# A change to a kernel

A Trainium2 kernel in raw Bass. Each change is traced through the code before it is run; then its result is given, and at the end why.

## The inputs

From the reference program:

~~~python
D_MODEL = 1024
BATCH = 1
SEQ = 128
DEPTH = 2
DEC_BATCH = 1
DEC_SEQ = 1024
PAST_LEN = 128
GRID_W = 64
HEAD_DIM = 64
N_EVEN = (DEPTH + 1) // 2
N_ODD = DEPTH // 2
Q_BLOCK = 128
A_HEADS = D_MODEL // 128
A_KV_HEADS = A_HEADS // 4
A_WINDOW = 128
A_BLOCK = 128
ROPE_BASE = 10000.0
HY_CH = D_MODEL // 2
HY_ORDER = 2
HY_SHORT = 3
HY_EMB = 33
HY_FILT_W = 64
HY_FAST_DECAY = 0.3
HY_SLOW_DECAY = 1.5
HY_DECAY_TARGET = 1e-2
HY_SHIFT = 0.05
C_HEADS = D_MODEL // 128
C_SHORT = 3
C_CHUNK = 64
D_HEADS = D_MODEL // 128
NA_KH_MAX = 8
NA_KW = 16
N_EXPERTS = 16
EC_CAPACITY = 2
MOE_D_FF = D_MODEL
EPS = 1e-6
NEG_INF = -1e30
A_Q_W = A_HEADS * HEAD_DIM
A_KV_W = A_KV_HEADS * HEAD_DIM
EVEN_IN = A_Q_W + 2 * A_KV_W + 3 * HY_CH
EVEN_MIX = A_Q_W + HY_CH
C_W = C_HEADS * HEAD_DIM
D_W = D_HEADS * HEAD_DIM
ODD_IN = 4 * C_W + 4 * C_HEADS + 3 * D_W
ODD_MIX = C_W + D_W
kernel_name = 'hybrid_diffusion_trunk_step'
~~~

The reference program's inputs, by name, type and shape:

~~~text
x_prompt: float32 [1, 128, 1024]
x_sample: float32 [1, 1024, 1024]
cache_attn_k: float32 [1, 1, 128, 2, 64]
cache_attn_v: float32 [1, 1, 128, 2, 64]
state_delta: float32 [1, 1, 2, 8, 64, 64]
cache_na_k: float32 [1, 1, 128, 8, 64]
cache_na_v: float32 [1, 1, 128, 8, 64]
c: float32 [1, 1024]
c_ctx: float32 [1024]
w_ada: float32 [2, 1024, 6144]
b_ada: float32 [2, 6144]
norm_mix: float32 [2, 1024]
norm_ffn: float32 [2, 1024]
norm_final: float32 [1024]
even_w_in: float32 [1, 1024, 2304]
even_w_out: float32 [1, 1024, 1024]
attn_sink: float32 [1, 8]
hy_conv_w: float32 [1, 3, 1536]
hy_conv_b: float32 [1, 1536]
hy_w1: float32 [1, 33, 64]
hy_b1: float32 [1, 64]
hy_w2: float32 [1, 64, 64]
hy_b2: float32 [1, 64]
hy_w3: float32 [1, 64, 2048]
hy_freq: float32 [1, 64]
hy_skip: float32 [1, 2, 512]
odd_w_in: float32 [1, 1024, 3616]
odd_w_out: float32 [1, 1024, 1024]
gdn_conv_w: float32 [1, 3, 1536]
gdn_a_log: float32 [1, 2, 8]
gdn_dt_bias: float32 [1, 2, 8]
gdn_norm: float32 [1, 64]
na_rpb: float32 [1, 8, 15, 31]
moe_router: float32 [2, 1024, 16]
moe_w_gate: float32 [2, 16, 1024, 1024]
moe_w_up: float32 [2, 16, 1024, 1024]
moe_w_down: float32 [2, 16, 1024, 1024]
~~~

## The kernel

This version passes the check below. Parts that the changes do not touch are left out, as marked.

~~~python
import math
from contextlib import ExitStack
import numpy as np
import concourse.bass as bass
from concourse import mybir
F32 = mybir.dt.float32
U32 = mybir.dt.uint32
F32R = mybir.dt.float32r
ALU = mybir.AluOpType
ACT = mybir.ActivationFunctionType
AX = mybir.AxisListType
P = 128
D = 1024
KD = D // P
TS = 1024
# ... lines 16 to 24 left out
MIX = 512
# ... lines 26 to 35 left out
    def __init__(self, eng, sem, base=0):
        self.eng, self.sem, self.base, self.n = eng, sem, base, 0
# ... lines 38 to 59 left out
    def sb(self, name, shape, dt=F32):
        return self.ctx.enter_context(self.nc.sbuf_tensor(f"{self.name}_{name}", shape, dt))
    def ps(self, name, shape, dt=F32):
        return self.ctx.enter_context(self.nc.psum_tensor(f"{self.name}_{name}", shape, dt))
    def sem(self, name):
        self.sems.append(self.ctx.enter_context(self.nc.semaphore(f"{self.name}_{name}")))
        return self.sems[-1]
# ... lines 67 to 76 left out
def side_by_side(nc, cond, panels, outs, done):
    for k in range(KD):
        for q, (panel, out) in enumerate(zip(panels, outs)):
# ... lines 80 to 106 left out
        for at, width, _ in token_groups():
# ... lines 108 to 121 left out
        at, width, _ = token_groups()[group]
# ... lines 123 to 130 left out
        for at, width, _ in token_groups():
# ... lines 132 to 150 left out
def load_x(sp, io, x, sems, source, only=None):
# ... lines 152 to 155 left out
def three_passes(nc, out, lhs, rhs, ks, first=True, last=True):
    passes = [(k, a, b) for k in ks for a, b in ((0, 0), (0, 1), (1, 0))]
    for n, (k, a, b) in enumerate(passes):
# ... lines 159 to 162 left out
def project(nc, io, keep, l, spare=None):
# ... lines 164 to 179 left out
    with Stage(nc, f"proj{l}") as s:
# ... lines 181 to 277 left out
        def _(pe):
# ... lines 279 to 289 left out
            for p, (_, width) in enumerate(panels):
# ... lines 291 to 319 left out
        def _(act):
# ... lines 321 to 329 left out
            def take_rows(n):
# ... lines 331 to 333 left out
                nc.scalar.activation(out[n % 4][:], banks[n % 6][:, 0:tmw], ACT.Copy).then_inc(tm_done, 1)
            for t in range(3):
                root(t)
            for t in range(NT):
                act.wait_ge(taken, 2 * t + 2)
                nc.scalar.activation(hT_high[:, :, t * P:(t + 1) * P], hT_raw[t % 2][:], ACT.Copy).then_inc(hT_up, 1)
# ... lines 340 to 347 left out
            for c in range(CC):
                if c >= 2:
                    act.wait_ge(zf_done, c - 1)
                for g in range(3):
                    act.wait_ge(mm_done, n + 1)
                    for lo, hi, to in ((g * TG, min((g + 1) * TG, TS), 1), (max(g * TG, TS), (g + 1) * TG, 2)):
                        if lo < hi:
                            ins = nc.scalar.activation(z[c % 2][:, lo + to:hi + to], banks[n % 6][:, lo - g * TG:hi - g * TG], ACT.Copy)
# ... lines 356 to 485 left out
def attention_units(nc, io, keep, plan, m):
# ... lines 487 to 495 left out
    order = list(range(ready[0])) + [NT] + list(steady.values())
# ... lines 497 to 500 left out
    with Stage(nc, f"attnrun{l}") as s:
# ... lines 502 to 552 left out
        def turn_keys(pe, n):
            i = order.index(n)
# ... lines 555 to 568 left out
        def turn_queries(pe, n):
            i = order.index(n)
# ... lines 571 to 668 left out
        def _(pe):
            for n in order[:ready[0] + 1]:
# ... lines 671 to 700 left out
            if even:
                pe.wait_ge(m_taken, MG)
                for i, rows in enumerate((64, 96)):
# ... lines 704 to 706 left out
        def _(dve):
# ... lines 708 to 753 left out
            def take_keys(n):
                i = order.index(n)
# ... lines 756 to 769 left out
            for n in order[:ready[0] + 1]:
# ... lines 771 to 799 left out
        def _(act):
# ... lines 801 to 811 left out
            def take_probs(u):
# ... lines 813 to 816 left out
                nc.scalar.activation(pT[:, u % 4, 0:n], pt[u % RT][:, 0:n], ACT.Copy).then_inc(pT_done, 1)
            def take_sums(g):
# ... lines 819 to 821 left out
                nc.scalar.activation(rT[:], pn[0:8, 0, :], ACT.Copy).then_inc(rT_done, 1)
            def take_spread(g):
# ... lines 824 to 826 left out
                nc.scalar.activation(spread[:], pn[:], ACT.Copy).then_inc(spread_done, 1)
            def take_queries(n):
                act.wait_ge(q_turned, order.index(n) + (n < NT and order.index(n) <= ready[0] or 0))
                nc.scalar.activation(QT[:, :, n * P:(n + 1) * P], pn[:], ACT.Copy, scale=HD ** -0.5).then_inc(q_taken, 1)
# ... lines 831 to 833 left out
            else:
                nc.scalar.activation(m["bias_mid"][:, 4:8, 1:8, :], m["bias"][:, 4:8, 3:10, :], ACT.Copy).then_inc(mid_set, 1)
            for n in order[:ready[0]]:
# ... lines 837 to 841 left out
            for p in range(NPR):
# ... lines 843 to 855 left out
                if not even and p == 8:
                    act.wait_ge(bb_in, 16)
                    nc.scalar.activation(neg_bb[:], bb[:], ACT.Copy, scale=-1.0)
# ... lines 859 to 862 left out
                if p - 1 in m_pairs:
# ... lines 864 to 867 left out
                    for q in range(4):
                        ins = nc.scalar.activation(m_part[:, q * MW:(q + 1) * MW], m_bank(q), ACT.Copy)
# ... lines 870 to 872 left out
        def solve_blocks(pool):
# ... lines 874 to 893 left out
            for j in range(BASE - 1):
                c, i = j + 1, BASE - 1 - j
                prod = E_small[:].rearrange("p t i c -> p (t i c)")[:, 0:NT * c * i].rearrange("p (t c i) -> p t c i", t=NT, c=c)
                link(nc.gpsimd.tensor_tensor(prod, Y[:, :, 0:c, j:j + 1].broadcast_to([P, NT, c, i]),
                                             M[:, :, c:BASE, j].unsqueeze(2).broadcast_to([P, NT, c, i]), ALU.mult))
                link(nc.gpsimd.tensor_tensor(Y[:, :, 0:c, c:BASE], Y[:, :, 0:c, c:BASE], prod, ALU.add))
# ... lines 900 to 931 left out
        def _(sp):
            for i, n in enumerate(list(range(ready[0])) + [NT] + list(range(ready[0], NT))):
# ... lines 934 to 957 left out
            for g, (t, _, _) in enumerate(groups):
# ... lines 959 to 976 left out
def modulation_and_filters(nc, io, keep):
    FW = 64
    QUARTERS = FIRST // BANK
    with Stage(nc, "front") as s:
# ... lines 981 to 1013 left out
        sp_ = s.ps("sum", [P, 2, MIX])
# ... lines 1015 to 1023 left out
        dft_done, act_done, dve_done, ones_set = s.sem("dft_done"), s.sem("act_done"), s.sem("dve_done"), s.sem("ones_set")
# ... lines 1025 to 1032 left out
        def _(sp):
            sp.dma_start(feats[0:33, :], io["feats"]).then_inc(mlp_in, 16)
            sp.dma_start(w1[:], io["hy_w1"][0]).then_inc(mlp_in, 16)
            for half in range(2):
                sp.dma_start(w2[:, half, :], io["hy_w2"][0]).then_inc(mlp_in, 16)
                for i, n in enumerate(("hy_b1", "hy_b2", "hy_freq")):
# ... lines 1039 to 1066 left out
        def _(pe):
# ... lines 1068 to 1105 left out
            for t in range(NT):
                for o in range(2):
                    if t:
                        pe.wait_ge(ab_done, 2 * t + o - 1)
                    for j, rows_of in enumerate((slice(0, FW), slice(FW, P))):
# ... lines 1111 to 1127 left out
            for n, (q, o, cs) in enumerate(jobs):
# ... lines 1129 to 1140 left out
                mm.then_inc(dft_done, 1)
        @blk.scalar
        def _(act):
# ... lines 1144 to 1146 left out
            for n, g in enumerate(("norm_mix", "norm_ffn")):
# ... lines 1148 to 1182 left out
            for n, (q, o, cs) in enumerate(jobs):
                m = n // 2
                even_taps, odd_taps = hp[:, 2 * (n % 2), :], hp[:, 2 * (n % 2) + 1, :]
                act.wait_ge(dft_done, n + 1)
                if q == 8:
# ... lines 1188 to 1190 left out
                    nc.scalar.activation(turned_q[:, n % 2, :], even_taps, ACT.Copy).then_inc(act_done, 1)
# ... lines 1192 to 1194 left out
                ins = nc.scalar.activation(phases[m % 2][:, :, cs, 1, :], by_chunk(even_taps), ACT.Copy)
                if cs == 0:
                    if m:
                        act.wait_ge(dve_done, m)
                    for i in range(2):
                        ins = nc.scalar.activation(turned_q[:, i, :], odd_taps, ACT.Copy, scale=twist[:, q, i:i + 1])
# ... lines 1201 to 1212 left out
        def _(dve):
# ... lines 1214 to 1227 left out
            for j, op in enumerate((ALU.add, ALU.subtract)):
                half = slice(FW * j, FW * (j + 1))
                nc.vector.tensor_tensor(w3_mix[half], w3[half, 0], w3[half, 1], op).then_inc(w3_mixed, 1)
            reduce(1)
            dve.wait_ge(win_in, 32)
            dve.wait_ge(sin_done, 2)
            def take_larger(t):
                dve.wait_ge(abs_parts, t + 1)
                nc.vector.tensor_tensor(larger[t % 2], larger[t % 2], abs_diff, ALU.max).then_inc(abs_done, 1)
            for t in range(NT):
                if t == NTS:
                    take_larger(t - 1)
                    dve.wait_ge(abs_done, t)
                wa, wb = win[:, t, :], win_b[:, t // NTS, :]
                for o in range(2):
                    dve.wait_ge(h_done, 4 * t + 2 * o + 2)
                    cut = slice(o * MIX, (o + 1) * MIX)
                    if t in ENDS:
                        nc.vector.tensor_tensor(A[:, o, :], hp[:, o, :], wa, ALU.mult)
                        nc.vector.tensor_tensor(B[:, o, :], hp[:, 2 + o, :], wb, ALU.mult).then_inc(ab_done, 1)
                    else:
                        nc.vector.tensor_tensor(taps[:, t, 0, cut], hp[:, o, :], wa, ALU.mult)
                        nc.vector.tensor_tensor(taps[:, t, 1, cut], hp[:, 2 + o, :], wa, ALU.mult).then_inc(ab_done, 1)
                if t in ENDS:
                    dve.wait_ge(ab_done, 2 * t + 2)
                    a, b = A.rearrange("p o c -> p (o c)"), B.rearrange("p o c -> p (o c)")
                    nc.vector.tensor_tensor(taps[:, t, 0, :], a, b, ALU.add)
                    nc.vector.tensor_tensor(taps[:, t, 1, :], a, b, ALU.subtract).then_inc(taps_done, 1)
                if t and t not in ENDS:
                    take_larger(t - 1)
                if t == 1:
                    dve.wait_ge(small_in, 16 * 6)
                    dve.wait_ge(row_mm, QUARTERS)
                    for q in range(QUARTERS):
                        at = slice(q * BANK, (q + 1) * BANK)
                        nc.vector.tensor_tensor(rows[:, at], bk[1][32 * q:32 * q + 2, :], rows[:, at], ALU.add).then_inc(row_done, 1)
            take_larger(NTS)
            dve.wait_ge(taps_done, len(ENDS))
            take_sums(dve, 0)
            take_sums(dve, 1)
            dve.wait_ge(gain_done, 1)
            dve.wait_ge(turned, 2)
            coefficients(nc, keep, 0, 0, bk[0], 0, 2 * KD)
            dve.wait_ge(cf_in, 80)
            for m in range(PAIRS):
                q, dst = m // 2, phases[m % 2]
                cos, sin, minus_sin = (twist[:, q, i:i + 1] for i in range(3))
                dve.wait_ge(dft_done, 2 * m + 2)
                dve.wait_ge(act_done, 2 * m + 1)
                by_sin, (cos_r, sin_r) = by_chunk(hp[:, 3, :]), (by_chunk(turned_q[:, i, :]) for i in range(2))
                nc.vector.scalar_tensor_tensor(dst[:, :, 0, 2, :], by_sin, minus_sin, cos_r, ALU.mult, ALU.add)
                nc.vector.scalar_tensor_tensor(dst[:, :, 0, 0, :], by_sin, sin, cos_r, ALU.mult, ALU.add)
                nc.vector.scalar_tensor_tensor(dst[:, :, 1, 2, :], by_sin, cos, sin_r, ALU.mult, ALU.add)
                nc.vector.scalar_tensor_tensor(dst[:, :, 1, 0, :], by_sin, cos, sin_r, ALU.mult, ALU.subtract).then_inc(dve_done, 1)
class Signal:
    def __init__(self, i):
        self.i = i
        self.L = (TS, TP)[i]
        self.at = (0, TS)[i]
        self.half = self.L // 2
        self.rows = min(self.half, P)
        self.nt = self.half // self.rows
        self.ft = self.L // P
        self.phases = (2, 1)[i]
def hyena_signals(nc, io, keep):
    NCH = MIX // P
    HC = MIX // 2
    SPECS = 4
    sample, prompt = Signal(0), Signal(1)
    blocks = [(g, o, h) for o in range(2) for g in (sample, prompt) for h in range(2)]
    S0A, S0B, P0A, P0B, S1A, S1B, P1A, P1B = range(8)
    with Stage(nc, "hyena") as s:
        u_of = [s.sb("u", [P, NCH, TS]), s.sb("u_prompt", [P, NCH, TP])]
        eo_of = [s.sb("eo", [P, NCH, 2, TS // 2]), s.sb("eo_prompt", [P, NCH, 2, TP // 2])]
        eoT_of = [s.sb("eoT", [P, 4, 2, MIX]), s.sb("eoT_prompt", [P, 1, 2, MIX])]
        Y_of = [s.sb("Y", [P, 4, 2, 2, MIX]), s.sb("Y_prompt", [P, 1, 2, 1, MIX])]
        gate = s.sb("gate", [P, 2, TS])
        fwd = s.sb("fwd", [P, 2, 2, TS // 2])
        bwd = s.sb("bwd", [P, 2, 4, TS // 4])
        fwd_p = s.sb("fwd_p", [64, 2, P])
# ... lines 1308 to 1313 stand in the diff
        turn_banks = [s.ps(f"turn{i}", [P, BANK]) for i in range(2)]
        freq_banks = [s.ps(f"freq{i}", [P, 2, HC]) for i in range(2)]
# ... lines 1316 to 1322 stand in the diff
            s.sem(n) for n in ("folded", "turned", "turn_taken", "dft_done", "prod_done", "y_done", "inv_done", "odd_done", "conv_step", "u_done"))
        u_out = s.sem("u_out")
        blk = s.block()
        turn0 = [sum(2 * g.nt for g, _, _ in blocks[:b]) for b in range(9)]
        freq0 = [sum(g.ft for g, _, _ in blocks[:b]) for b in range(9)]
        three = lambda i: spec[i][:].rearrange("p (s v c) -> p s v c", s=2, v=3)
        two = lambda i: spec[i][:, 0:2 * HC].rearrange("p (s c) -> p s c", s=2)
        both = lambda i: prod[:, i].rearrange("p y k s r c -> p (y k s r c)")[:, 0:4 * HC].rearrange("p (k s c) -> p k s c", k=2, s=2)
        in_time = lambda a, g: a.rearrange("p (j r) -> p r j", r=g.phases)
# ... lines 1332 to 1337 stand in the diff
        def _(sp):
            def u_load(i, h):
                at, L = ((0, TS), (TS, TP))[i]
                for c in (2 * h, 2 * h + 1):
                    sp.dma_start(u_of[i][:, c, :], io["conv"][0][c * P:(c + 1) * P, at:at + L]).then_inc(u_in[i][h], 16)
            def fwd_load(f):
                for i in range(2):
                    sp.dma_start(fwd[:, i, :, f * P:(f + 1) * P],
                                 io["sig_dft"][i].rearrange("(t p) f -> p t f", p=P)[:, :, f * P:(f + 1) * P]).then_inc(fwd_in[f], 16)
            def spec_load(b, fs):
                g, o, h = blocks[b]
                for f in fs:
# ... lines 1350 to 1355 stand in the diff
                        sp.dma_start(two(n % SPECS), io["spec_p"][:, o, :, h * HC:(h + 1) * HC]).then_inc(spec_in[n % SPECS], 16)
            def gate_load(i):
                g, o, h = blocks[i // 2]
                if i >= 2:
                    sp.wait_ge(u_done, i - 1)
                row = MIX * (1 + o) + channels(i // 2)[i % 2] * P
                sp.dma_start(gate[:, i % 2, 0:g.L], io["conv"][0][row:row + P, g.at:g.at + g.L]).then_inc(gate_in[i % 2], 16)
            def result_out(i):
                g, _, _ = blocks[i // 2]
                c = channels(i // 2)[i % 2]
                sp.wait_ge(u_done, i + 1)
                sp.dma_start(io["mixT"][0][MIX + c * P:MIX + (c + 1) * P, g.at:g.at + g.L], u_of[g.i][:, c, :]).then_inc(u_out, 16)
            u_load(0, 0)
            fwd_load(0)
            spec_load(S0A, range(0, 2))
            u_load(0, 1)
            fwd_load(1)
            spec_load(S0A, range(2, 4))
            for f in range(2, 4):
                fwd_load(f)
            for h in range(2):
                u_load(1, h)
                sp.dma_start(fwd_p[:, h], io["sig_dft_p"][h]).then_inc(fwd_p_in, 16)
            spec_load(S0A, range(4, 8))
            for i in range(2):
                sp.dma_start(bwd_p[:, i], io["sig_idft_p"][i]).then_inc(bwd_in, 16)
                sp.dma_start(bwd[:, i], io["sig_idft"][i].rearrange("(t p) n -> p t n", p=P)).then_inc(bwd_in, 16)
                sp.dma_start(skip[:, i], io["hy_skip"][0, i].rearrange("(c p) -> p c", p=P), allow_slow_non_contiguous=True).then_inc(bwd_in, 16)
            gate_load(0)
            gate_load(1)
            spec_load(S0B, range(8))
            spec_load(P0A, range(1))
            spec_load(P0B, range(1))
            spec_load(S1A, range(0, 2))
            gate_load(2)
            gate_load(3)
            spec_load(S1A, range(2, 4))
            gate_load(4)
            gate_load(5)
            spec_load(S1A, range(4, 8))
            gate_load(6)
            gate_load(7)
            spec_load(S1B, range(0, 4))
            gate_load(8)
            gate_load(9)
            spec_load(S1B, range(4, 8))
            spec_load(P1A, range(1))
            spec_load(P1B, range(1))
            for i in range(8, 16):
                result_out(i)
                if i + 2 < 16:
                    gate_load(i + 2)
            sp.wait_ge(u_out, 16 * 2 * NCH)
        @blk.tensor
        def _(pe):
            def turn(b):
                g, _, _ = blocks[b]
                pe.wait_ge(folded, 2 * (b + 1))
                for t in range(g.nt):
                    for part in range(2):
                        n = turn0[b] + 2 * t + part
                        if n >= 2:
                            pe.wait_ge(turn_taken, n - 1)
                        for j, c in enumerate(channels(b)):
                            mm = nc.tensor.transpose(turn_banks[n % 2][0:g.rows, j * P:(j + 1) * P], eo_of[g.i][:, c, part, t * g.rows:(t + 1) * g.rows], keep.ident[:])
                        mm.then_inc(turned, 1)
            def forward(b, fs):
                g, o, h = blocks[b]
                pe.wait_ge(turn_taken, turn0[b + 1])
                for f in fs:
                    n = freq0[b] + f
                    if g.i == 0 and o == 0 and h == 0:
                        pe.wait_ge(fwd_in[f // 2], 32)
                    if g.i == 1 and o == 0 and h == 0:
# ... lines 1430 to 1435 stand in the diff
                            continue
                        chunk = slice(h * HC + f % 2 * P, h * HC + f % 2 * P + P)
                        for t in range(2):
                            mm = nc.tensor.matmul(freq_banks[n % 2][:, cs, :], fwd[:, cs, t, f // 2 * P:(f // 2 + 1) * P], eoT_of[0][:, t::2, cs, chunk], start=t == 0, stop=t == 1)
                    mm.then_inc(dft_done, 1)
            def backward(b, js):
                g, _, _ = blocks[b]
                pe.wait_ge(y_done, 2 * freq0[b + 1])
                if b == 0:
                    pe.wait_ge(bwd_in, 96)
                for j in js:
                    i, c = 2 * b + j, channels(b)[j]
                    if i >= 2:
                        pe.wait_ge(conv_done, 3 * (i - 1) - 1)
                    width, tiles = g.half // g.phases, g.ft // g.phases
                    for cs in range(2):
                        for r in range(g.phases):
                            for f in range(tiles):
                                rhs = bwd[:, cs, f, :] if g.i == 0 else bwd_p[:, cs, :]
                                mm = nc.tensor.matmul(time_banks[i % 2][:, cs, r * width:(r + 1) * width], Y_of[g.i][:, f, cs, r, c * P:(c + 1) * P], rhs, start=f == 0, stop=f == tiles - 1)
                    mm.then_inc(inv_done, 1)
            turn(S0A)
            forward(S0A, range(0, 6))
            turn(S0B)
            forward(S0A, range(6, 8))
            forward(S0B, range(0, 6))
            turn(P0A)
            turn(P0B)
            forward(S0B, range(6, 8))
            backward(S0A, (0, 1))
            forward(P0A, range(1))
            forward(P0B, range(1))
            backward(S0B, (0,))
            turn(S1A)
            backward(S0B, (1,))
            forward(S1A, range(0, 6))
            turn(S1B)
            forward(S1A, range(6, 8))
            backward(P0A, (0, 1))
            backward(P0B, (0, 1))
            forward(S1B, range(0, 6))
            turn(P1A)
            turn(P1B)
            forward(S1B, range(6, 8))
            backward(S1A, (0, 1))
            forward(P1A, range(1))
            forward(P1B, range(1))
            backward(S1B, (0, 1))
            backward(P1A, (0, 1))
            backward(P1B, (0, 1))
        @blk.scalar
        def _(act):
            def take_turned(b):
                g, _, h = blocks[b]
                for n in range(turn0[b], turn0[b + 1]):
# ... lines 1491 to 1496 stand in the diff
                    i, at = 2 * b + j, 4 * o + channels(b)[j]
                    act.wait_ge(inv_done, i + 1)
                    if i >= 2:
# ... lines 1500 to 1517 stand in the diff
        def _(dve):
            def fold(b):
                g, o, h = blocks[b]
                n, u, eo = g.half, u_of[g.i], eo_of[g.i]
                if o == 0:
                    dve.wait_ge(u_in[g.i][h], 32)
                else:
                    dve.wait_ge(u_done, 2 * (b - 4) + 2)
                    dve.wait_ge(turned, turn0[b - 3])
                for c in channels(b):
                    later, earlier = in_time(u[:, c, n:2 * n], g), in_time(u[:, c, 0:n], g)[:, :, ::-1]
                    nc.vector.tensor_tensor(by_phase(eo[:, c, 0, :], g), later, earlier, ALU.add)
                    nc.vector.tensor_tensor(by_phase(eo[:, c, 1, :], g), later, earlier, ALU.subtract).then_inc(folded, 1)
            def multiply(b, fs):
                g = blocks[b][0]
                for f in fs:
                    n = freq0[b] + f
                    dve.wait_ge(dft_done, n + 1)
                    dve.wait_ge(spec_in[n % SPECS], 16 * (n // SPECS + 1))
                    if n >= 2:
                        dve.wait_ge(y_done, 2 * (n - 1))
                    orders = (slice(None), slice(None, None, -1))
                    if g.i:
                        for k, order in enumerate(orders):
# ... lines 1542 to 1548 stand in the diff
                    dve.wait_ge(prod_done, 2 * n + 2)
                    a = prod[:, n % 2, 0].rearrange("p k s r c -> p (k s) r c")
                    nc.vector.tensor_tensor(a[:, :, 0, :], a[:, :, 0, :], a[:, :, 1, :], ALU.add).then_inc(summed, 1)
            def convolve(b, js):
                g, o, _ = blocks[b]
                h, L, u = g.half, g.L, u_of[g.i]
                for j in js:
                    i, c = 2 * b + j, channels(b)[j]
                    at = 4 * o + c
                    scale, even, odds = keep.tap_scale[:, g.i, at:at + 1], by_phase(time_banks[i % 2][:, 0, 0:h], g), by_phase(odd[:, i % 2, 0:h], g)
                    dve.wait_ge(odd_done, i + 1)
                    if b == 0:
                        dve.wait_ge(bwd_in, 96)
                    nc.vector.scalar_tensor_tensor(in_time(conv[:, h:2 * h], g), even, scale, odds, ALU.mult, ALU.add).then_inc(conv_done, 1)
                    nc.vector.scalar_tensor_tensor(in_time(conv[:, 0:h], g)[:, :, ::-1], even, scale, odds, ALU.mult, ALU.subtract).then_inc(conv_done, 1)
                    dve.wait_ge(conv_done, 3 * i + 2)
                    nc.vector.scalar_tensor_tensor(conv[:, 0:L], u[:, c, 0:L], skip[:, o, c:c + 1], conv[:, 0:L], ALU.mult, ALU.add).then_inc(conv_done, 1)
                    dve.wait_ge(conv_done, 3 * i + 3)
                    dve.wait_ge(gate_in[i % 2], 16 * (i // 2 + 1))
                    nc.vector.tensor_tensor(u[:, c, 0:L], conv[:, 0:L], gate[:, i % 2, 0:L], ALU.mult).then_inc(u_done, 1)
                    dve.wait_ge(u_done, i + 1)
            fold(S0A)
            fold(S0B)
            multiply(S0A, range(0, 2))
            fold(P0A)
            fold(P0B)
            multiply(S0A, range(2, 8))
            multiply(S0B, range(8))
            convolve(S0A, (0, 1))
            multiply(P0A, range(1))
            multiply(P0B, range(1))
            fold(S1A)
            convolve(S0B, (0, 1))
            multiply(S1A, range(0, 2))
            fold(S1B)
            multiply(S1A, range(2, 8))
            convolve(P0A, (0, 1))
            convolve(P0B, (0, 1))
            multiply(S1B, range(0, 2))
            fold(P1A)
            fold(P1B)
            multiply(S1B, range(2, 8))
            convolve(S1A, (0, 1))
            multiply(P1A, range(1))
            multiply(P1B, range(1))
            convolve(S1B, (0, 1))
            convolve(P1A, (0, 1))
            convolve(P1B, (0, 1))
        @blk.gpsimd
        def _(pool):
            for b, (g, o, h) in enumerate(blocks):
                if o:
                    pool.wait_ge(inv_done, 2 * (b - 4) + 2)
                half = slice(h * HC, (h + 1) * HC)
                for f in range(g.ft):
                    n = freq0[b] + f
                    if g.i:
                        pool.wait_ge(prod_done, 2 * n + 2)
                        for k, op in enumerate((ALU.subtract, ALU.add)):
# ... lines 1608 to 1613 stand in the diff
                    pool.wait_ge(odd_summed, sums(b) + f + 1)
                    pool.wait_ge(summed, sums(b) + f + 1)
                    for k, op in enumerate((ALU.subtract, ALU.add)):
                        nc.gpsimd.tensor_tensor(Y_of[0][:, f // 2, k, :, chunk], prod[:, n % 2, :, k, 0, 0, :], prod[:, n % 2, :, k, 1, 0, :], op).then_inc(y_done, 1)
RAW_ROOM = 14
CUT_ROOM = 8
def weight_order():
    order = []
    for e in range(E):
        order += [(e, m, k) for k in range(KD) for m in "gu"]
        if e:
            order += [(e - 1, "d", k) for k in range(KD)]
    return order + [(E - 1, "d", k) for k in range(KD)]
def weight_rows(io, l, e, m, k):
    return io[{"g": "moe_w_gate", "u": "moe_w_up", "d": "moe_w_down"}[m]][l, e, k * P:(k + 1) * P, :]
def raw_rows(wall, n):
    return wall[:, (n % RAW_ROOM) * D:(n % RAW_ROOM + 1) * D]
class SplitOperands:
    RAW = 4
    def __init__(self, s):
        self.wo = [s.sb(f"wo_{n}", [P, KD, D], F32R) for n in ("high", "low")]
        self.mix = [[s.sb(f"mix_{n}{i}", [P, KD, P], F32R) for i in range(2)] for n in ("high", "low")]
        self.mix_raw = [s.sb(f"mix_raw{i}", [P, KD, P]) for i in range(self.RAW)]
class Tokens:
    def __init__(self, s):
        self.xg = [s.sb(f"xg{i}", [P, D]) for i in range(2)]
        self.xpT = s.sb("xpT", [P, KD, E // PG, P])
        self.xg_in = [s.pool_dma_sem(f"xg_in{i}") for i in range(2)]
    def fetch(self, nc, io, keep, e):
        nc.gpsimd.indirect_dma_start(out=self.xg[e % 2][:], out_offset=None, in_=io["xn"],
                                     in_offset=bass.IndirectOffsetOnAxis(ap=keep.slot_s[:, e:e + 1], axis=0)).then_inc(self.xg_in[e % 2], 16)
PG = P // CAP_P
GROUPS = ((0, 4, 0), (4, 4, 0), (NTS, 1, 1))
PASSES = ((0, 0), (0, 1), (1, 0))
STEPS = KD * len(PASSES)
def mix_out(nc, io, keep, l, wall, split, tokens):
    w = io["even_w_out" if l == 0 else "odd_w_out"][0].rearrange("(k p) n -> p k n", p=P)
    with Stage(nc, f"out{l}") as s:
        split_rest = s.sb("split_rest", [P, 3 * KD * D - RAW_ROOM * D])
        XR, NR = 4, 3
        x = s.sb("x", [P, XR, D])
        xn = s.sb("xn", [P, NR, D])
        xT = s.sb("xT", [P, KD, T])
        wo_raw = xT[:].rearrange("p k t -> p (k t)")[:, 0:KD * D].rearrange("p (k n) -> p k n", n=D)
        RAW = split.RAW
        gate = s.sb("gate", [P, 2, D])
        wr = s.sb("wr", [P, KD, E])
        w_mod = s.sb("w_mod", [P, 2, KD, E])
        shift_part = s.sb("shift_part", [P, KD, 2, E])
        ones = s.sb("ones", [P, P])
        shift_row = s.sb("shift_row", [P, 2, E])
        xgp = [s.sb(f"xgp{g}", [P, D]) for g in range(E // PG)]
        rows_p = s.sb("rows_p", [P, E // PG], U32)
        ss = s.sb("ss", [P, NT])
        rstd = s.sb("rstd", [P, NT])
        eps = s.sb("eps", [P, 1])
        logT = s.sb("logT", [112, P])
        lg = s.sb("lg", [P, NT, E])
        red = s.sb("red", [P, 2, NT])
        HALF = TS // 2
        LATE = 32
        aff = s.sb("aff", [LATE + E, HALF])
        affp = s.sb("affp", [E, TP])
        best = s.sb("best", [LATE + E, CAP_S])
        place = s.sb("place", [LATE + E, CAP_S], U32)
        placep = s.sb("placep", [E, CAP_P], U32)
        late = s.sb("late", [E, 2, CAP_S])
        early = s.sb("early", [E, CAP_S])
        top = s.sb("top", [E, SLOTS])
        idxf = s.sb("idxf", [E, SLOTS])
        acc = [s.ps(f"acc{i}", [P, 2, BANK]) for i in range(2)]
        turn_bank = [s.ps(f"turn{i}", [P, BANK]) for i in range(2)]
        rt = [s.ps(f"rt{i}", [P, BANK]) for i in range(2)]
        x_in = [s.sem(f"x_in{t}") for t in range(NT)]
        mix_in, wo_in, w_in = [s.sem(f"mix_in{i}") for i in range(RAW)], [s.sem(f"wo_in{k}") for k in range(KD)], s.sem("w_in")
        wo_up, wo_cut, mix_up, mix_cut = (s.sem(n) for n in ("wo_up", "wo_cut", "mix_up", "mix_cut"))
        gate_in, wr_in, cleared, parts_set, shift_done = (s.sem(n) for n in ("gate_in", "wr_in", "cleared", "parts_set", "shift_done"))
        acc_done, gated, x_done = s.sem("acc_done"), s.sem("gated"), s.sem("x_done")
        squared, rooted, recip, xn_done = (s.sem(n) for n in ("squared", "rooted", "recip", "xn_done"))
        turned, taken, taken_last = s.sem("turned"), s.sem("taken"), s.sem("taken_last")
# ... lines 1694 to 1762 left out
        def _(pe):
# ... lines 1764 to 1853 left out
            for n, src in enumerate((idxf, top)):
# ... lines 1855 to 1857 left out
            for n, src in enumerate((idxf, top)):
# ... lines 1859 to 1872 left out
        def _(act):
            def round_mix(t):
# ... lines 1875 to 1877 left out
                nc.scalar.activation(split.mix[0][t % 2][:], split.mix_raw[t % RAW][:], ACT.Copy).then_inc(mix_up, 1)
            def take_turned(t):
                for f in range(2):
                    act.wait_ge(turned, 2 * t + f + 1)
                    nc.scalar.activation(xT[:, 4 * f:4 * f + 4, t * P:(t + 1) * P], turn_bank[f][:].rearrange("p (k t) -> p k t", t=P), ACT.Copy).then_inc(taken, 1)
# ... lines 1883 to 1889 left out
            def scale_x(t):
                act.wait_ge(recip, t + 1)
                nc.scalar.activation(xn[:, t % NR, :], x[:, t % XR, :], ACT.Copy, scale=rstd[:, t:t + 1]).then_inc(xn_done, 1)
            def take_logits(g):
# ... lines 1894 to 1898 left out
                nc.scalar.activation(logT[0:rows, :], rt[0][0:rows, 0:P], ACT.Copy).then_inc(log_taken, 1)
# ... lines 1900 to 1903 left out
            for k in range(KD):
                act.wait_ge(wo_in[k], 16)
                nc.scalar.activation(split.wo[0][:, k, :], wo_raw[:, k, :], ACT.Copy).then_inc(wo_up, 1)
# ... lines 1907 to 2057 left out
def experts(nc, io, keep, l, wall, tokens):
    order = weight_order()
    place = {chunk: n for n, chunk in enumerate(order)}
    small = {}
    units = 0
    for e, m, k in order:
        small[e, m, k] = units
        units += m != "g"
    with Stage(nc, f"moe{l}") as s:
# ... lines 2067 to 2094 left out
        def _(sp):
# ... lines 2096 to 2099 left out
            for n, chunk in enumerate(order):
                if n >= RAW_ROOM:
                    sp.wait_ge(small_done, 4 * (small[order[n - RAW_ROOM]] + 1))
# ... lines 2103 to 2124 left out
        def _(pe):
# ... lines 2126 to 2150 left out
            def big(bank, stat, e, m, k):
# ... lines 2152 to 2154 left out
                for i, (a, b) in enumerate(((0, 0), (0, 1), (1, 0))):
# ... lines 2156 to 2214 left out
        def _(act):
# ... lines 2216 to 2225 left out
            def round_h(e, half):
                act.wait_ge(h_turned, 2 * e + half + 1)
                nc.scalar.activation(hT_high[:, 4 * half:4 * half + 4, :], turn_bank[:].rearrange("p (f t) -> p f t", f=4), ACT.Copy).then_inc(hT_up, 1)
            def take_hp(e):
                act.wait_ge(hp_turned, e + 1)
                src = turn_bank[:, 0:256].rearrange("p (f a c) -> p a f c", f=4, a=2)[:, :, :, 0:CAP_P]
                nc.scalar.activation(hpT[:], src, ACT.Copy).then_inc(hpT_done, 1)
            def round_tokens(e):
                act.wait_ge(x_set, NF * (e + 1))
                nc.scalar.activation(xT_high[e % 2][:], xT[:], ACT.Copy).then_inc(x_up, 1)
            def round_first(i):
                act.wait_ge(x_set, i + 1)
                nc.scalar.activation(xT_high[0][:, 4 * i:4 * i + 4], xT[:, 4 * i:4 * i + 4], ACT.Copy).then_inc(x_up, 1)
            for n, (e, m, k) in enumerate(order):
# ... lines 2240 to 2243 left out
                nc.scalar.activation(w_high[n % CUT_ROOM][:], raw_rows(wall, n), ACT.Copy).then_inc(w_up, 1)
# ... lines 2245 to 2263 left out
        def _(dve):
# ... lines 2265 to 2306 left out
            for n, (e, m, k) in enumerate(order):
# ... lines 2308 to 2411 left out
def delta_prepare(nc, io, keep, m):
# ... lines 2413 to 2418 left out
    with Stage(nc, "gdnp") as s:
# ... lines 2420 to 2437 left out
        silu_done, squared, summed, pick_set = (s.sem(n) for n in ("silu_done", "squared", "summed", "pick_set"))
# ... lines 2439 to 2445 left out
        def _(sp):
# ... lines 2447 to 2450 left out
            for i, c in enumerate(ORDER):
# ... lines 2452 to 2465 left out
        def _(pe):
            def sum_heads(i):
# ... lines 2468 to 2472 left out
                mm.then_inc(summed, 1)
# ... lines 2474 to 2522 left out
        def _(act):
# ... lines 2524 to 2540 left out
            act.wait_ge(summed, NORMED)
# ... lines 2542 to 2546 left out
            for t in range(NT):
                act.wait_ge(back, t + 1)
                at = slice(t * P, (t + 1) * P)
                nc.scalar.activation(QK[:, 0, :, at], back_q[:].rearrange("p (j t) -> p j t", j=4), ACT.Copy).then_inc(back_taken, 1)
                nc.scalar.activation(QK[:, 1, :, at], back_k[:].rearrange("p (j t) -> p j t", j=4), ACT.Copy).then_inc(back_taken, 1)
        @blk.vector
        def _(dve):
# ... lines 2554 to 2576 left out
            for i in range(NORMED):
                dve.wait_ge(silu_done, i + 1)
                if i >= ROOM:
                    dve.wait_ge(summed, i - ROOM + 1)
# ... lines 2581 to 2592 left out
def delta_blocks(nc, io, keep, m):
# ... lines 2594 to 2596 left out
    with Stage(nc, "gdna") as s:
# ... lines 2598 to 2601 left out
        side = s.sb("side", [P, 2])
# ... lines 2603 to 2615 left out
        def _(sp):
            for i, name in enumerate(("gcT", "betaT")):
# ... lines 2618 to 2636 left out
        def _(pe):
            for i, src in enumerate((gc, beta)):
# ... lines 2639 to 2653 left out
        def _(act):
            for i in range(2):
                act.wait_ge(row_turned, i + 1)
                nc.scalar.activation(rows[:, i, :], pk[i][:, 0, :], ACT.Copy)
                nc.scalar.activation(rest[:, i, :], pk[i][0:ROWS - P, 4, :], ACT.Copy).then_inc(row_taken, 1)
            for t in range(NT):
                for dst, bank, mm, out, taken in ((kk, pk, kk_mm, kk_out, kk_taken), (qk, pq, qk_mm, qk_out, qk_taken)):
# ... lines 2661 to 2665 left out
                    nc.scalar.activation(by_head(dst[t % 2]), by_bank(bank[t % 2]), ACT.Copy).then_inc(taken, 1)
        @blk.vector
        def _(dve):
            nc.vector.tensor_reduce(side[:], own[:].rearrange("p (g u) -> p u g", u=2), axis=AX.X, op=ALU.add).then_inc(side_set, 1)
            dve.wait_ge(side_set, 1)
            for t in range(NT):
# ... lines 2672 to 2678 left out
                nc.vector.tensor_scalar(part[:], cut[i][:, :, 0, :], side[:, 0:1], None, ALU.mult).then_inc(part_done, 1)
# ... lines 2680 to 2682 left out
                nc.vector.scalar_tensor_tensor(diag[i][:], cut[i][:, :, 1, :], side[:, 1:2], part[:], ALU.mult, ALU.add).then_inc(diag_done, 1)
def delta_chunks(nc, io, keep, m):
# ... lines 2685 to 2690 left out
    first = [t not in [x[0] for x in items[:i]] for i, (t, _, _) in enumerate(items)]
    tiles = [t for (t, _, _), f in zip(items, first) if f]
    second = [i for i, f in enumerate(first) if not f]
# ... lines 2694 to 2698 left out
    with Stage(nc, "gdnc") as s:
# ... lines 2700 to 2708 left out
        S = s.sb("S", [P, 4, J, HD])
# ... lines 2710 to 2750 left out
        w_in, eps_set, joined, squared, summed, gated, silu_done, rooted, recip, y_done, turned_out, evicted = (
            s.sem(n) for n in ("w_in", "eps_set", "joined", "squared", "summed", "gated", "silu_done", "rooted", "recip", "y_done", "turned_out", "evicted"))
# ... lines 2753 to 2763 left out
        def added(k):
            return sum(not f for f in first[:second[k] + 1])
# ... lines 2766 to 2975 left out
        def _(act):
            def set_blocks(p, part):
# ... lines 2978 to 2981 left out
                for b in range(part * NB // 2, (part + 1) * NB // 2):
                    ins = nc.scalar.activation(Tm[p % 2][:, :, b * BASE:(b + 1) * BASE], Tc[p % 2][:], ACT.Copy, scale=own[:, b:b + 1])
                if part:
                    ins.then_inc(T_set, 1)
            def pick_keys(p):
                d = items[p][1]
                act.wait_ge(kg_done, p + 1)
                for li in range(LAST):
# ... lines 2990 to 2993 left out
                    nc.scalar.activation(dst, src, ACT.Copy).then_inc(kl_done, 1)
# ... lines 2995 to 3008 left out
            def take_later(n):
                d = items[n][1]
                for r in range(2):
                    act.wait_ge(T_turned, turned(n, 1, r))
                    for x in range(2):
                        src = slice(32 * (2 * x + 1 - d), 32 * (2 * x + 1 - d) + 32)
                        dst = slice(HALF * r + 32 * x, HALF * r + 32 * x + 32)
                        nc.scalar.activation(TT1[dst], bb[r][src], ACT.Copy).then_inc(TT_taken, 1)
            def take_all(n):
                for r in range(2):
                    act.wait_ge(T_turned, turned(n, 2, r))
                    nc.scalar.activation(TT[n % 2][:, r:HEADS:2, :], bb[r][:], ACT.Copy).then_inc(TT_taken, 1)
# ... lines 3021 to 3029 left out
            def root(ks):
                act.wait_ge(summed, ks.stop)
                act.wait_ge(eps_set, 1)
                nc.scalar.activation(ss[:, ks], ss[:, ks], ACT.Sqrt, bias=eps[:], scale=1.0 / HD).then_inc(rooted, 1)
            def evict(k):
# ... lines 3035 to 3039 left out
                nc.scalar.activation(oT[k % 4][:], bb[k % 2][:], ACT.Copy, scale=w[:, 0:1]).then_inc(evicted, 1)
# ... lines 3041 to 3082 left out
        def _(dve):
# ... lines 3084 to 3100 left out
            def sum_heads(k):
                dve.wait_ge(squared, k + 1)
                nc.vector.tensor_reduce(ss[:, k, :], heads(sq(k)), axis=AX.X, op=ALU.add).then_inc(summed, 1)
# ... lines 3104 to 3116 left out
            for n in range(N_IT + 2):
                live, q, e = n < N_IT, n - 1, n - 2
                if 0 <= q < N_IT:
                    t, d, st = items[q]
                    dve.wait_ge(kq_mm, q + 1)
                    if q >= 2:
                        dve.wait_ge(o_added, sum(not f for f in first[:q - 1]))
# ... lines 3124 to 3277 left out
def constants():
    f = np.float32
    i, j = np.arange(P)[:, None], np.arange(P)[None, :]
    none, before, after = np.zeros((P, P), f), np.where(j >= i, f(0), f(NEG)), np.where(j <= i, f(0), f(NEG))
# ... lines 3282 to 3292 left out
    for L in (TS, TP):
        n = np.arange(L)
        order = np.concatenate([n[0::2], n[1::2]]) if L == TS else n
# ... lines 3296 to 3299 left out
        feats.append(np.concatenate([tt, np.cos(ph), -np.sin(ph)], axis=1)[order].T)
        lo, hi = math.log(1e-2) / 1.5, math.log(1e-2) / 0.3
        deltas = np.abs(np.linspace(lo, hi, MIX, dtype=f))
        w = (np.exp((-tt * deltas).astype(np.float64)) + 0.05)[order]
        wins.append(w)
        head = w[0:P].copy()
# ... lines 3306 to 3309 left out
        if L == TS:
            freq = freq[0:L // 2]
            a = np.outer(order, freq)
# ... lines 3313 to 3316 left out
        else:
            a = np.outer(order, freq)
# ... lines 3319 to 3376 left out
~~~

## The check

Each version is built for the chip and then run in the instruction-level simulator with its race detector on. The run must end, and the outputs must be finite and agree with the reference within bounds. A version can fail by a data race, a semaphore race, a deadlock, NaN or inf, wrong values, a read of memory that it has not written, or a refusal by the build. The simulator fills memory that was never written with NaN and refuses most reads of bytes that still belong to an earlier tile.

## Change 1, to the kernel above

~~~diff
--- before.py
+++ after.py
@@ -1308,6 +1308,7 @@
         bwd_p = s.sb("bwd_p", [P, 2, 64])
         spec = [s.sb(f"spec{i}", [P, 2 * 3 * P]) for i in range(SPECS)]
         prod = s.sb("prod", [P, 2, 2, 2, 2, 2, P])
+        side = [s.sb(f"side{i}", [P, 2, HC]) for i in range(2)]
         odd = s.sb("odd", [P, 2, TS // 2])
         conv = s.sb("conv", [P, TS])
         skip = s.sb("skip", [P, 2, NCH])
@@ -1316,7 +1317,7 @@
         time_banks = [s.ps(f"time{i}", [P, 2, BANK]) for i in range(2)]
         u_in = [[s.sem(f"u_in{i}{h}") for h in range(2)] for i in range(2)]
         fwd_in, fwd_p_in, bwd_in = [s.sem(f"fwd_in{f}") for f in range(4)], s.sem("fwd_p_in"), s.sem("bwd_in")
-        summed, odd_summed = s.sem("summed"), s.sem("odd_summed")
+        summed, odd_summed, copied, crossed = s.sem("summed"), s.sem("odd_summed"), s.sem("copied"), s.sem("crossed")
         spec_in = [s.sem(f"spec_in{i}") for i in range(SPECS)]
         gate_in = [s.sem(f"gate_in{i}") for i in range(2)]
         folded, turned, turn_taken, dft_done, prod_done, y_done, inv_done, odd_done, conv_done, u_done = (
@@ -1332,6 +1333,8 @@
         by_phase = lambda a, g: a.rearrange("p (r j) -> p r j", r=g.phases)
         def sums(b):
             return sum(g.ft for g, _, _ in blocks[:b] if g.i == 0)
+        def copies(n):
+            return sum(1 for b, (g, _, _) in enumerate(blocks) for m in range(freq0[b], freq0[b + 1]) if g.i == 0 and m < n)
         def channels(b):
             return (2 * blocks[b][2], 2 * blocks[b][2] + 1)
         @blk.sync
@@ -1350,6 +1353,7 @@
                     n = freq0[b] + f
                     if n >= SPECS:
                         sp.wait_ge(prod_done, 2 * (n - SPECS + 1))
+                        sp.wait_ge(crossed, copies(n - SPECS + 1))
                     if g.i == 0:
                         sp.dma_start(spec[n % SPECS][:], io["spec"][f // 2, o, :, 2 * h + f % 2].rearrange("p s v c -> p (s v c)")).then_inc(spec_in[n % SPECS], 16)
                     else:
@@ -1430,6 +1434,7 @@
                         pe.wait_ge(fwd_p_in, 32)
                     if n >= 2:
                         pe.wait_ge(prod_done, 2 * (n - 1))
+                        pe.wait_ge(copied, copies(n - 1))
                     for cs in range(2):
                         if g.i:
                             mm = nc.tensor.matmul(freq_banks[n % 2][:, cs, :], fwd_p[:, cs, :], eoT_of[1][0:g.rows, 0, cs, h * HC:(h + 1) * HC], start=True, stop=True)
@@ -1491,6 +1496,14 @@
                     t, part = divmod(n - turn0[b], 2)
                     act.wait_ge(turned, n + 1)
                     nc.scalar.activation(eoT_of[g.i][0:g.rows, t, part, h * HC:(h + 1) * HC], turn_banks[n % 2][0:g.rows, 0:HC], ACT.Copy).then_inc(turn_taken, 1)
+            def copy(b, fs):
+                for f in fs:
+                    n = freq0[b] + f
+                    c = copies(n)
+                    act.wait_ge(dft_done, n + 1)
+                    if c >= 2:
+                        act.wait_ge(crossed, c - 1)
+                    nc.scalar.activation(side[c % 2][:], freq_banks[n % 2][:], ACT.Copy).then_inc(copied, 1)
             def take_odd(b, js):
                 g, o, _ = blocks[b]
                 for j in js:
@@ -1500,18 +1513,26 @@
                         act.wait_ge(conv_done, 3 * (i - 1) - 1)
                     nc.scalar.activation(odd[:, i % 2, 0:g.half], time_banks[i % 2][:, 1, 0:g.half], ACT.Copy, scale=keep.tap_scale[:, g.i, at:at + 1]).then_inc(odd_done, 1)
             take_turned(S0A)
+            copy(S0A, range(0, 6))
             take_turned(S0B)
+            copy(S0A, range(6, 8))
+            copy(S0B, range(0, 6))
             take_turned(P0A)
             take_turned(P0B)
+            copy(S0B, range(6, 8))
             take_odd(S0A, (0, 1))
             take_odd(S0B, (0,))
             take_turned(S1A)
             take_odd(S0B, (1,))
+            copy(S1A, range(0, 6))
             take_turned(S1B)
+            copy(S1A, range(6, 8))
             take_odd(P0A, (0, 1))
             take_odd(P0B, (0, 1))
+            copy(S1B, range(0, 6))
             take_turned(P1A)
             take_turned(P1B)
+            copy(S1B, range(6, 8))
             for b in (S1A, S1B, P1A, P1B):
                 take_odd(b, (0, 1))
         @blk.vector
@@ -1542,7 +1563,7 @@
                             nc.vector.tensor_tensor(both(n % 2)[:, k], freq_banks[n % 2][:], two(n % SPECS)[:, order, :], ALU.mult).then_inc(prod_done, 1)
                         continue
                     for y in (1, 0):
-                        for k, order in enumerate(orders):
+                        for k, order in enumerate(orders[0:2 - y]):
                             ins = nc.vector.tensor_tensor(prod[:, n % 2, y, k].rearrange("p s r c -> p s (r c)"), freq_banks[n % 2][:],
                                                           three(n % SPECS)[:, order, 1 - y:3 - y, :].rearrange("p s v c -> p s (v c)"), ALU.mult)
                         ins.then_inc(prod_done, 1)
@@ -1608,6 +1629,12 @@
                             nc.gpsimd.tensor_tensor(Y_of[1][:, f, k, 0, half], both(n % 2)[:, k, 0, :], both(n % 2)[:, k, 1, :], op).then_inc(y_done, 1)
                         continue
                     chunk = slice(h * HC + f % 2 * P, h * HC + f % 2 * P + P)
+                    c = copies(n)
+                    pool.wait_ge(copied, c + 1)
+                    pool.wait_ge(spec_in[n % SPECS], 16 * (n // SPECS + 1))
+                    nc.gpsimd.tensor_tensor(prod[:, n % 2, 1, 1].rearrange("p s r c -> p s (r c)"), side[c % 2][:],
+                                            three(n % SPECS)[:, ::-1, 0:2, :].rearrange("p s v c -> p s (v c)"), ALU.mult).then_inc(crossed, 1)
+                    pool.wait_ge(crossed, c + 1)
                     pool.wait_ge(prod_done, 2 * n + 1)
                     a = prod[:, n % 2, 1].rearrange("p k s r c -> p (k s) r c")
                     nc.gpsimd.tensor_tensor(a[:, :, 0, :], a[:, :, 0, :], a[:, :, 1, :], ALU.add).then_inc(odd_summed, 1)
~~~

### Trace

1. The hunks, in order.
- New SBUF tiles `side0`, `side1`, each `[P, 2, HC]` fp32.
- New semaphores `copied`, `crossed`.
- `copies(n)` counts the sample-block frequencies with index below `n`.
- `spec_load` gains `sp.wait_ge(crossed, copies(n - SPECS + 1))`.
- PE `forward` gains `pe.wait_ge(copied, copies(n - 1))`.
- ACT gains `copy`: reads PSUM `freq_banks[n % 2]`, writes `side[c % 2]`, increments `copied`.
- ACT's program gains eight `copy` calls over S0A, S0B, S1A, S1B.
- DVE `multiply` runs `orders[0:2 - y]`, which drops the product `y = 1, k = 1`.
- Pool computes that product from `side[c % 2]` and `three(n % SPECS)` into `prod[:, n % 2, 1, 1]`, increments `crossed` and waits on it.

2. Numbers. `HC = 256`, so `side` is 2 KiB per partition per tile, 4 KiB in all; the stage total cannot be formed. A `freq_banks` tile is `[P, 2, 256]` fp32, 2048 bytes, the size of one PSUM bank. Sample `ft = 8`. `TP` is left out, but `multiply(P0A, range(1))` fixes prompt `ft = 1`. So `freq0 = [0, 8, 16, 17, 18, 26, 34, 35, 36]`. `copies(n)` is `n` up to 16, stays 16 for `n = 16, 17, 18`, is `n - 2` from 18 to 34, and 32 at the end.

3. Operands. ACT reads fp32 PSUM and writes SBUF, both `[P, 2, 256]`, which ScalarE may do. The Pool product reads `side` and `spec` and writes `prod`, all SBUF, so the PSUM ban on GpSimd is respected. Shapes: output `p s (r c)` is `[P, 2, 256]`; `three(...)[:, ::-1, 0:2, :]` merges `v` (step 128, count 2) with `c` into 256 contiguous elements, and `s` steps by -384 inside the partition. A step of -384 fits the 16-bit step field; on a negative middle step for GpSimd in particular the Trainium skill does not say, so that stays a small open risk.

4. Values. For `y = 1`, `orders[0:1]` leaves `k = 0`; for `y = 0` both remain. The dropped product used `order = ::-1` and `1 - y:3 - y = 0:2`, and Pool uses exactly these, with `side` an fp32 copy of the bank. `ins.then_inc(prod_done, 1)` still fires once per `y`, two per `n`. The arithmetic is unchanged.

5. `side` slots. Is `side[c % 2]` read before it is written, or overwritten early? Pool waits `copied >= c + 1`, reached by copy `c`. ACT waits `crossed >= c - 1` for `c >= 2`: for `c = 2` that is 1, the Pool product `c = 0`, which read `side0`. At `n = 18`, `c = 16`, the wait is 15, product `c = 14`, slot 0. At `n = 33`, `c = 31`, the wait is 30, product 29, slot 1. Both directions close.

6. PE against ACT on the bank. `forward` at `n` rewrites the bank of `n - 2`. `copies(n - 1)` counts copies of `m <= n - 2`: `n = 2` gives 1, `n = 16` gives 15 (copy of 14), `n = 17` gives 16 (copy of 15), `n = 18` gives 16, `n = 20` gives `copies(19) = 17` (copy of 18), `n = 35` gives 32 (copy of 33). The overwrite is held back each time, and `act.wait_ge(dft_done, n + 1)` orders the read after the matmul.

7. `spec` slots. The load of `n` reuses the slot of `n - 4`. `copies(n - 3)` includes `m = n - 4`: `n = 4` waits `crossed >= 1`, `n = 19` waits 16 (product of 15), `n = 22` waits 17 (product of 18). Pool's `spec_in[n % 4] >= 16 * (n // 4 + 1)` cannot be filled by the next load on that slot, because that load needs this product's `crossed`. No semaphore race arises here.

8. `prod[:, n % 2, 1, 1]` on Pool. The earlier reader of this region is the final Pool operation of `n - 2` with `k = 1`, on the same engine. The new write carries no `y_done` wait of its own. Is there an indirect order? Copy `n` needs `dft_done >= n + 1`, which needs `prod_done >= 2 * (n - 1)`, from `multiply` at `n - 2`, which waited only for `y_done` of `n - 4`. So no semaphore names the `y_done` of `n - 2` directly. Between them lie the Pool operations of `n - 1`, with `pool.wait_ge(summed, ...)` for `n - 1`; that DVE sum waited only for `y_done >= 2 * (n - 2)`, trip `n - 3`. The order found so far is program order on Pool, each core on its own 16 partitions; the Trainium skill's page "GPSIMD Engine Reference" warns of reads of partitions that a different core wrote. Whether the detector accepts it is open. At `n = 18` the earlier tenant is `both(0)` from prompt `n = 16`, whose 1024 elements cover only `y = 0`, so there is no overlap. The read after the new write is closed by `pool.wait_ge(crossed, c + 1)`.

9. Deadlock. ACT's order follows PE's. `take_turned(S0A)` precedes `copy(S0A, 0..5)`, PE then does `turn(S0B)` and needs copy 4 for `n = 6`, already issued. `forward(P0A)` at 16 needs copy 14, and ACT issues copies 14, 15 before `take_odd(S0A)`. Copy 18 needs `crossed >= 15`, done before Pool reaches the prompt blocks. Pool at S1A waits `inv_done >= 2`, met by `backward(S0A)`. Pool at S1B waits `inv_done >= 4`, met before `forward(S1A)`. The new SP waits name products whose own `spec` loads were issued earlier. No cycle appears.

10. ACT against DVE on the bank. ACT does `act.wait_ge(dft_done, n + 1)` and then reads `freq_banks[n % 2][:]`. DVE does `dve.wait_ge(dft_done, n + 1)` and then reads the same `freq_banks[n % 2][:]` three times. Does any wait separate them? DVE's waits in `multiply` are `dft_done`, `spec_in`, `y_done` and `prod_done`; none is `copied`. ACT's waits in `copy` are `dft_done` and `crossed`; none is `prod_done`. At `n = 0`, `c = 0`: ACT waits only `dft_done >= 1`; DVE waits `dft_done >= 1` and `spec_in[0] >= 16`. One increment releases both onto bank `freq0`, all 128 partitions. Indirect chains do not help later: `crossed >= c - 1` and `y_done >= 2 * (n - 1)` both refer to trip `n - 2`. The Trainium skill's page "PSUM — Partial Sum Buffer" states that two engines on one bank and quadrant at once raise a collision, ScalarE reads against VectorE reads included. The existing `time_banks` pair is handled differently: its two halves are separate banks, and `dve.wait_ge(odd_done, i + 1)` orders DVE after ACT. The new pair has neither protection, so it is an unordered bank conflict on all 32 sample trips.

11. Weighing. The lack of order in step 10 holds on every schedule and is met at `n = 0`, before anything else the change adds. The Pool write in step 8, first relevant at `n = 2`, is only a possible second race of the same class. The negative step on GpSimd and the extra 4 KiB are small build risks. The remaining doubt is whether the detector reports two reads of one bank. The forecast is a data race: a PSUM bank conflict between ACT's copy and DVE's products on `freq_banks[0]`.

Verdict before the run: it fails with a data race (chance of passing: 17 in 100).

### Result

The version failed with a data race.

~~~text
PsumBankConflict: PSUM bank conflict (core 0): DVE READ(hyena_freq0) and the earlier Activation READ(hyena_freq0) both use PSUM bank 2, partitions 0-31, and nothing orders them: the earlier instruction is Activation instruction #391 and engine DVE is only synchronized with Activation instructions through #390.
Prior Instruction I-6423 : ACT Activation wait:S[hyena_dft_done]>=1 out=[dt.float32@hyena_side0_set:[[512, 128], [1, 512]]] in=[dt.float32@hyena_freq0_set:[[512, 128], [1, 512]], 0, 1, 0] func=ActivationFunctionType.Copy  update:S[hyena_copied]++1
Current Instruction I-6640 : DVE TensorTensor wait:S[hyena_spec_in0]>=16 out=[dt.float32@hyena_prod_set+1024:[[4096, 128], [1, 512]]] in=[dt.float32@hyena_freq0_set:[[512, 128], [1, 512]], dt.float32@hyena_spec0_set:[[768, 128], [384, 2], [1, 256]]] op=AluOpType.mult  update:S[hyena_prod_done]++1
~~~

## Trying a fix

Step 10 found it: Activation #391 is copy 0 (I-6423), and DVE's product I-6640 shares bank 2, `hyena_freq0`, synchronized only through #390. DVE must wait on `copied`; every sample trip passes there. Step 8's reuse of `prod` likewise gains a `y_done` wait.

~~~diff
--- before.py
+++ after.py
@@ -1563,4 +1563,5 @@
                             nc.vector.tensor_tensor(both(n % 2)[:, k], freq_banks[n % 2][:], two(n % SPECS)[:, order, :], ALU.mult).then_inc(prod_done, 1)
                         continue
+                    dve.wait_ge(copied, copies(n) + 1)
                     for y in (1, 0):
                         for k, order in enumerate(orders[0:2 - y]):
@@ -1632,4 +1633,6 @@
                     c = copies(n)
                     pool.wait_ge(copied, c + 1)
+                    if n >= 2:
+                        pool.wait_ge(y_done, 2 * (n - 1))
                     pool.wait_ge(spec_in[n % SPECS], 16 * (n // SPECS + 1))
                     nc.gpsimd.tensor_tensor(prod[:, n % 2, 1, 1].rearrange("p s r c -> p s (r c)"), side[c % 2][:],
~~~

Count `copies(n) + 1` is copy `n` itself, so DVE reads each bank after ACT; `dft_done` already orders the next copy there after DVE. Copy `n` needs only earlier Pool products, whose DVE sums precede this wait, so no cycle appears. Pool's count covers trip `n - 2`, both prompt increments included. No memory is added. The negative step on GpSimd remains a modest risk; a pass is likely. Chance of passing: 89 in 100.

The patched version passed the check.

The run confirms that both waits pass together; the patched version was not run on a chip. The DVE wait cures the conflict and gives up the overlap of ACT's copy with DVE's reads of that bank. The Pool wait adds no order that the reuse of `prod[:, n % 2, 1, 1]` lacked: in the sample trip between, Pool already waits on `crossed` and `odd_summed`. PE's `copied` wait is now redundant. The forecast's "Copy `n` needs only earlier Pool products" is false: it also waits for `dft_done >= n + 1`.

## Why change 1 failed

The deciding rule comes from the Trainium skill, "PSUM — Partial Sum Buffer": two engines may not access one bank and quadrant at once, reads against reads included. Before the change DVE was the bank's only reader, ordered after PE by `dft_done`.

By that page a chip would be harmed whenever the reads overlap: error status 1004 and mostly wrong data (not run).

The trace in hindsight. Step 10 decided it, with the right pair at `n = 0`. One detail there is false without effect: at `n = 18` and `n = 19` the wait `crossed >= c - 1` names trips 14 and 15, not `n - 2`. The result settles step 11's doubt: two reads of one bank are reported. The patched version leaves the reversed step and `side` untouched, so it builds and simulates them cleanly; that settles nothing about the chip. Step 8's possible second race is none, for the reason that follows; the first message does not name it. Step 8 passes over Pool's own waits on `crossed` and `odd_summed` in the sample trip between, on instructions that Pool issues after the earlier read. Step 2 inferred prompt `ft = 1` with `TP` left out; step 10 assumed `BANK`, also left out, is one bank.

To carry over. When a change makes a second engine access a PSUM bank and quadrant that another engine already uses, check that semaphores, directly or through a chain, order the two accesses against each other, even if both are reads; two readers that only wait on the same matmul semaphore are not ordered against each other.
